# A change to a kernel

A Trainium2 kernel in Tile for eight cores. Each change is traced through the code before it is run; then its result is given, and at the end why.

## The inputs

From the reference program:

~~~python
D_MODEL = 1024
BATCH = 1
SEQ = 512
DEPTH = 2
CHUNK = 64
N_META = 16
BLOCK_Q = 128
N_PAD = BLOCK_Q - N_META
N_MIXERS = 2
D_FF = 2816
RMS_EPS = 1e-6
NEG_INF = -1e30
DA_HEADS = 8
DA_HEAD_DIM = D_MODEL // DA_HEADS // 2
DA_V_DIM = 2 * DA_HEAD_DIM
DA_QK_WIDTH = DA_HEADS * 2 * DA_HEAD_DIM
DA_IN_WIDTH = 2 * DA_QK_WIDTH + DA_HEADS * DA_V_DIM
GLA_HEADS = 4
GLA_KEY_WIDTH = D_MODEL // 2
GLA_VAL_WIDTH = D_MODEL
GLA_DK = GLA_KEY_WIDTH // GLA_HEADS
GLA_DV = GLA_VAL_WIDTH // GLA_HEADS
GLA_GATE_RANK = 16
GLA_GATE_NORM = 16.0
GLA_IN_WIDTH = 2 * GLA_KEY_WIDTH + 2 * GLA_VAL_WIDTH + GLA_GATE_RANK
N_A = (DEPTH + 1) // 2
N_B = DEPTH // 2
kernel_name = "hybrid_diffattn_gla_macaron"
_drawn_inputs = setup_float32
def setup_float32(seed: int = 0) -> dict:
    key = jax.random.key(0)
    ks = jax.random.split(key, 24)
    nrm = lambda k, shape, fan_in: jax.random.normal(k, shape, jnp.float32) * fan_in ** -0.5
    gain = lambda k, shape: 1.0 + 0.02 * jax.random.normal(k, shape, jnp.float32)
    return {
        "x": jax.random.normal(ks[0], (BATCH, SEQ, D_MODEL), jnp.float32),
        "meta": jax.random.normal(ks[1], (N_META, D_MODEL), jnp.float32),
        "ffn1_norm": gain(ks[2], (DEPTH, D_MODEL)),
        "ffn1_w_in": nrm(ks[3], (DEPTH, D_MODEL, 2 * D_FF), D_MODEL),
        "ffn1_w_out": nrm(ks[4], (DEPTH, D_FF, D_MODEL), D_FF),
        "mix_norm": gain(ks[5], (DEPTH, D_MODEL)),
        "ffn2_norm": gain(ks[6], (DEPTH, D_MODEL)),
        "ffn2_w_in": nrm(ks[7], (DEPTH, D_MODEL, 2 * D_FF), D_MODEL),
        "ffn2_w_out": nrm(ks[8], (DEPTH, D_FF, D_MODEL), D_FF),
        "da_w_in": nrm(ks[9], (N_A, D_MODEL, DA_IN_WIDTH), D_MODEL),
        "da_lambda": 0.1 * jax.random.normal(ks[10], (N_A, 4, DA_HEAD_DIM), jnp.float32),
        "da_subln": gain(ks[11], (N_A, DA_V_DIM)),
        "da_w_out": nrm(ks[12], (N_A, DA_HEADS * DA_V_DIM, D_MODEL), DA_HEADS * DA_V_DIM),
        "gla_w_in": nrm(ks[13], (N_B, D_MODEL, GLA_IN_WIDTH), D_MODEL),
        "gla_w_gate2": nrm(ks[14], (N_B, GLA_GATE_RANK, GLA_KEY_WIDTH), GLA_GATE_RANK),
        "gla_b_gate2": 0.1 * jax.random.normal(ks[15], (N_B, GLA_KEY_WIDTH), jnp.float32),
        "gla_norm": gain(ks[16], (N_B, GLA_DV)),
        "gla_w_out": nrm(ks[17], (N_B, GLA_VAL_WIDTH, D_MODEL), GLA_VAL_WIDTH),
        "final_norm": gain(ks[18], (D_MODEL,)),
    }
def setup_float32(seed=0):
    import zlib
    import numpy as np
    out = dict(_drawn_inputs(seed))
    spreads = {}
    factors = {'ffn1_norm': 3.421,
     'ffn2_norm': 5.683,
     'da_subln': 3.152,
     'gla_b_gate2': 2.676,
     'gla_norm': 6.579,
     'final_norm': 2.907}
    for name, (base, spread) in spreads.items():
        noise = np.random.default_rng([zlib.crc32(name.encode()), seed]).standard_normal(out[name].shape)
        drawn = base * np.exp(spread * noise) if base else spread * noise
        out[name] = __import__('jax').numpy.asarray(drawn.astype(out[name].dtype))
    for name, factor in factors.items():
        out[name] = (out[name] * factor).astype(out[name].dtype)
    return out
def setup_inputs():
    return {k: jnp.asarray(v).astype(jnp.bfloat16) for k, v in setup_float32(0).items()}
~~~

## The kernel

This version passes the check below. Parts that the changes do not touch are left out, as marked.

~~~python
from concourse import mybir
import concourse.bass as bass
from concourse.masks import make_identity
BF = mybir.dt.bfloat16
F32 = mybir.dt.float32
ACT = mybir.ActivationFunctionType
ALU = mybir.AluOpType
AX = mybir.AxisListType
ENG = mybir.EngineType
GROUPS = [list(range(8))]
CORES = ("core_a", "core_b", "hbm")
EPS = 1e-6
D, NT, FF, HC = 1024, 8, 2816, 352
PIECES = [(0, 128, 2), (128, 128, 0), (256, 128, 0), (384, 128, 0)]
LAM_INIT = 0.2
SHIFT = {
    "A0b": -2.5, "A1b": -2.2, "A1p": -2.2, "A2b": -2.2, "A3b": -2.2, "D0a": 0.8, "D0b": 1.1, "D0c": 0.7,
    "D1a": 1.5, "D1b": -1, "D1c": -5.9, "D1p": 3, "D2a": -0.1, "D2b": -2.3, "D2c": 5, "D2p": 3, "D3a": -1.1,
    "D3b": 0.6, "D3c": -0.7, "E0b": -0.8, "E0p": 0.3, "E1a": 1.1, "E1b": -0.8, "E1p": 2.6, "E2a": 0.3,
    "E2b": 2.4, "E2p": 1.6, "E3a": -2.8, "E3b": -1, "E3p": 2.9, "F0a": 2, "F0b": -5.2, "F0p": 1.3,
    "F1a": -0.1, "F1b": 1.9, "F2a": 2.1, "F2p": 1.3, "F3a": 3.4, "F3b": -0.7, "F3p": -0.5, "G0a": -3.2,
    "G0b": 0.4, "G0c": 0.4, "G0p": 0.2, "G1a": -0.1, "G1b": 0.5, "G1p": 0.2, "G2a": 0.1, "G2b": 0.4,
    "G2c": -0.5, "G2p": 0.2, "G3b": 0.4, "G3c": 0.5, "G3p": 0.2, "H0b": -0.5, "H1b": 0.6, "H1p": 3.7,
    "H2a": -0.1, "H2b": -2, "H2p": 3.3, "H3a": -0.9,
}
HK = ("00", "04", "10")
class Buf:
    def __init__(self, tmpl, slots=None, real=None, pre=(), psum=False):
        self.tmpl, self.slots, self.real, self.pre, self.psum = tmpl, slots, real, pre, psum
        self.slot, self.left = None, 0
        self.writers, self.readers, self.avail = {}, {}, {}
    def __getitem__(self, i):
        return View(self, (0,), self.pre + (("__getitem__", (i,), {}),), self.tmpl[i])
    def k(self, *keys):
        return Keyed(self, keys)
# ... lines 36 to 42 left out
class View:
# ... lines 44 to 52 left out
    def __getattr__(self, name):
        if name not in ("rearrange", "unsqueeze", "broadcast_to", "bitcast"):
# ... lines 55 to 68 left out
class Op:
    def __init__(self, eng, prio):
# ... lines 71 to 73 left out
        self.kind, self.next, self.at, self.part = None, None, 0.0, ""
# ... lines 75 to 84 left out
class Recorder:
# ... lines 86 to 90 left out
        self.tensor = Engine(self, "PE", nc.tensor)
# ... lines 92 to 100 left out
    def group(self, eng):
        return Group(self, eng)
# ... lines 103 to 154 left out
    def call(self, eng, dur, lat, reads, writes, fn, after=()):
# ... lines 156 to 168 left out
    def schedule(self):
# ... lines 170 to 194 left out
        slots, when, end = {}, {}, {}
        order, pool = [], None
# ... lines 197 to 284 left out
class Kernel:
# ... lines 286 to 296 left out
    def bank(self, cols=512, dt=F32):
        tmpl, _ = self.shape_of([128, 512 if dt == F32 else 1024], dt)
        pre = (("__getitem__", (slice(None),), {}),) + ((("bitcast", (BF,), {}),) if dt == BF else ())
        return Buf(tmpl, slots=self.banks, pre=pre, psum=True)
    def tmp(self, shape, dt, tag, bufs=2):
        tmpl, n = self.shape_of(shape, dt)
        cl = self.classes.setdefault(tag, {"n": 0, "rows": 0, "dt": dt, "slots": [], "bufs": bufs})
        assert cl["dt"] == dt
        cl["n"], cl["rows"] = max(cl["n"], n), max(cl["rows"], shape[0])
        cl["slots"].extend([None] * (bufs - len(cl["slots"])))
        pre = (("__getitem__", ((slice(0, shape[0]), slice(0, n)),), {}),)
        if len(shape) > 2:
            names = "abc"[: len(shape) - 1]
            eq = f"p ({' '.join(names)}) -> p {' '.join(names)}"
            dims = dict(zip(names[1:], shape[2:]))
            pre += (("rearrange", (eq,), dims),)
            tmpl = tmpl.rearrange(eq, **dims)
        return Buf(tmpl, slots=cl["slots"], pre=pre)
# ... lines 315 to 322 left out
    def constants_first(self):
# ... lines 324 to 328 left out
        self.ident = c.tile([128, 128], BF, name="ident")
# ... lines 330 to 341 left out
        for nm, v in (("epsD", D * EPS), ("epsA", 128 * EPS), ("epsG", 256 * EPS)):
# ... lines 343 to 356 left out
    def gains_first(self):
# ... lines 358 to 361 left out
        self.gi = {}
        for i, nm in enumerate(("ffn1_norm", "mix_norm", "ffn2_norm")):
            for l in range(2):
                self.gi[nm, l] = 16 * i + 8 * l
        self.gi["final", 0] = 48
    def gains_first_apply(self):
        nc = self.nc
        gp = self.bank(128, BF)
        self.grow1 = self.pers(self.grow1, {0: 2.9})
        nc.tensor.transpose(gp[:, 0:16], self.grow1[:], self.ident[0:16, 0:16])
        nc.vector.tensor_scalar(out=self.g.k(0)[:, 0:16], in0=gp[:, 0:16], scalar1=32.0, scalar2=None, op0=ALU.mult)
    def gains(self):
        nc, c, ins = self.nc, self.cp, self.ins
        pid = self.pid
        self.grow2 = rows = c.tile([48, 128], BF, name="grow2")
        nc.vector.memset(rows[:], 0.0)
        view = lambda a: a.rearrange("l (k p) -> (l k) p", p=128)
        nc.sync.dma_start(out=rows[0:16, :], in_=view(ins["mix_norm"]))
        nc.sync.dma_start(out=rows[16:32, :], in_=view(ins["ffn2_norm"]))
        nc.sync.dma_start(out=rows[32:40, :], in_=ins["final_norm"].rearrange("(k p) -> k p", p=128))
        nc.sync.dma_start(out=rows[40:41, :], in_=ins["da_subln"][0:1, :])
        gview = ins["gla_norm"][0:1, :]
        nc.sync.dma_start(out=rows[41:42, :], in_=gview[:, bass.ds((pid % 2) * 128, 128)])
        self.lp = c.tile([128, 4, 64], BF, name="lp")
        nc.sync.dma_start(out=self.lp[:], in_=ins["da_lambda"][0].partition_broadcast(128))
    def gains_apply(self):
        nc = self.nc
        gp = self.bank(128, BF)
        self.grow2 = self.pers(self.grow2, {0: 14.0})
        nc.tensor.transpose(gp[:, 0:48], self.grow2[:], self.ident[0:48, 0:48])
# ... lines 392 to 395 left out
        ):
            nc.vector.tensor_scalar(out=self.g.k(1)[:, dst : dst + b - a], in0=gp[:, a:b], scalar1=v, scalar2=None, op0=ALU.mult)
        self.g_sub, self.g_gla = self.g.k(1)[:, 56:57], self.g.k(1)[:, 57:58]
    def lam_sums(self):
# ... lines 400 to 402 left out
        nc.vector.tensor_tensor(out=pr[:], in0=lp[:, 0::2, :], in1=lp[:, 1::2, :], op=ALU.mult)
        self.lsum = self.pers(c.tile([128, 2], F32, name="lsum"))
        nc.vector.tensor_reduce(out=self.lsum[:], in_=pr[:], axis=AX.X, op=ALU.add)
    def lam(self):
# ... lines 407 to 410 left out
        nc.vector.tensor_tensor(out=self.lamt[:], in0=e[:, 0:1], in1=e[:, 1:2], op=ALU.subtract)
        nc.vector.tensor_scalar(out=self.lamt[:], in0=self.lamt[:], scalar1=LAM_INIT, scalar2=None, op0=ALU.add)
        self.lamc = self.pers(c.tile([32, 1], F32, name="lamc"))
        nc.vector.tensor_scalar(out=self.lamc[:], in0=self.lamt[0:32, :], scalar1=-1.0, scalar2=None, op0=ALU.mult)
# ... lines 415 to 421 stand in the diff
            self.wt[nm, l] = b
            if self.scratch is None:
                self.scratch = t_[:]
                b.avail = {"t0": 6.5, "t1": 7.0, "w0": 9.0, "w1": 9.0, "w2": 9.0}
            wiv = lambda v: v[:, 0:5632].rearrange("p (k t h) -> p k t h", k=8, t=2)
            wov = lambda v: v[:, 5632:8704].rearrange("p (i d) -> p i d", i=3)
            wi, wo = wiv(t_[:]), wov(t_[:])
            src = ins[nm + "_w_in"][l].rearrange("(k p) (t h) -> p k t h", p=128, t=2)
            n = 4 if nm == "ffn1" and l == 0 else 2
            for t in range(2):
                for kk in range(0, 8, n):
                    self.loads.append((wi[:, kk : kk + n, t, :], src[:, kk : kk + n, t, bass.ds(pid * HC, HC)], b.k(f"t{t}")[:, 0:1]))
            so = ins[nm + "_w_out"][l]
# ... lines 435 to 440 stand in the diff
        daw = w.tile([128, 8, 3, 128], BF, name="daw")
        b = self.pers(daw)
        src = ins["da_w_in"][0].rearrange("(k p) (t h) -> p k t h", p=128, t=3)
        for t in range(3):
            self.loads.append((daw[:, :, t, :], src[:, :, t, bass.ds(pid * 128, 128)], b.k(t)[:, 0, 0, 0:1]))
# ... lines 446 to 448 left out
        self.loads.append((dawo[:], ins["da_w_out"][0], self.dawo[:, 0:1]))
        ffn("ffn2", 0)
        ffn("ffn1", 1)
        gw = w.tile([128, 8, 640 + 16], BF, name="glaw")
        b = self.pers(gw)
# ... lines 454 to 459 stand in the diff
            (256, 128, 512 + head * 128),
            (384, 128, 1024 + own * 128),
            (512, 128, 1024 + oth * 128),
            (640, 16, None),
        ):
            cols = slice(3072, 3088) if frm is None else bass.ds(frm, n)
            self.loads.append((gw[:, :, at : at + n], src[:, :, cols], b.k(at)[:, 0, 0:1]))
            self.gw.append(b.k(at)[:, :, at : at + n])
        gwo = w.tile([128, D], BF, name="glawo")
        self.gwo = self.pers(gwo)
        self.loads.append((gwo[:], ins["gla_w_out"][0], self.gwo[:, 0:1]))
        wg = w.tile([17, 128], BF, name="wg2")
        self.wg = self.pers(wg)
        self.loads.append((wg[0:16, :], ins["gla_w_gate2"][0], self.wg[:, 0:1]))
        self.loads.append((wg[16:17, :], ins["gla_b_gate2"][0:1, :], self.wg[:, 0:1]))
        ffn("ffn2", 1)
    def load(self, n):
        for dst, src, _ in self.loads[:n]:
            self.raw.sync.dma_start(out=dst, in_=src)
        del self.loads[:n]
    def load_rest(self, at, step):
        rec, raw = self.nc, self.raw
        rec.prio = -4.0
        for q, (dst, src, v) in enumerate(self.loads):
            def go(dst=dst, src=src):
# ... lines 485 to 489 left out
                raw.sync.dma_start(out=dst, in_=src)
            i = rec.call("DVE", 0.06, 3.0, [], [v], go)
            rec.ops[i].at = at + q * step
        self.loads = []
    def load_x(self, p, eng):
        x0, nx, m = PIECES[p]
        t = self.io.tile([128, D], BF, name=f"xt{p}")
        eng.dma_start(out=t[:], in_=self.ins["x"][0, x0 : x0 + nx, :])
        self.xt.append(self.pers(t, {0: (3.0, 8.3, 10.5, 11.5)[p]}))
# ... lines 499 to 502 left out
    def load_own(self, i):
        nc = self.nc
        x0, nx, m = PIECES[i]
        w = nx // 8
# ... lines 507 to 509 left out
        nc.sync.dma_start(out=t[m : m + w, :], in_=self.ins["x"][0, bass.ds(self.pid * w + x0, w), :])
        self.xin.append(self.pers(t, {0: 14.0}))
    def start(self, p):
        nc = self.nc
        x0, nx, m = PIECES[p]
        gi = self.gi["ffn1_norm", 0]
        hn = self.hn[p]
# ... lines 517 to 519 left out
        for i, (xt, rows, at, cnt) in enumerate(parts):
            xs = self.tmp([128, D], BF, "xs" if i == 0 else "xsm", 2 if i == 0 else 1)
            xss.append(xs)
            if i == 0:
                if m:
                    nc.vector.memset(v[:, 1:2], 1.0)
                nc.scalar.activation(xs[0:rows, :], xt[0:rows, :], ACT.Square, accum_out=v[0:rows, 0:1])
            else:
                nc.vector.scalar_tensor_tensor(
                    out=xs[0:rows, :], in0=xt[0:rows, :], scalar=1.0, in1=xt[0:rows, :], op0=ALU.mult, op1=ALU.mult, accum_out=v[0:rows, 1:2]
# ... lines 530 to 533 left out
        for i, (xt, rows, at, cnt) in enumerate(parts):
            xs = xss[i]
            nc.vector.tensor_scalar(out=xs[0:rows, :], in0=xt[0:rows, :], scalar1=v[0:rows, 2 + i : 3 + i], scalar2=None, op0=ALU.mult)
            for k0 in (0, 4) if i == 0 else (0,):
                nk = 4 if i == 0 else 8
                pt = self.bank(1024, BF)
                with nc.group("PE"):
                    for k in range(nk):
                        nc.tensor.transpose(pt[:, k * rows : (k + 1) * rows], xs[0:rows, (k0 + k) * 128 : (k0 + k + 1) * 128], self.ident[0:rows, 0:rows])
                ptv = pt[:, 0 : nk * rows].rearrange("p (k r f) -> p r k f", k=nk, r=8)
                hv = hn.k(f"{i}{k0}")
                if k0 == 0:
                    gb = self.g.k(0)[:, gi : gi + nk].unsqueeze(1).unsqueeze(3).broadcast_to([128, 8, nk, cnt])
                    nc.vector.tensor_tensor(out=hv[:, :, 0:nk, at : at + cnt], in0=ptv, in1=gb, op=ALU.mult)
                else:
                    with nc.group("ACT"):
                        for k in range(nk):
                            nc.scalar.activation(hv[:, :, k0 + k, at : at + cnt], ptv[:, :, k, :], ACT.Copy, scale=self.g.k(0)[:, gi + k0 + k : gi + k0 + k + 1])
    def own(self, p):
        nc = self.nc
        n = self.w[p]
        pt = self.bank(8 * n, BF)
        with nc.group("PE"):
            for k in range(8):
                nc.tensor.transpose(pt[:, k * n : (k + 1) * n], self.xin[p][:, k * 128 : (k + 1) * 128], self.ident[0:n, 0:n])
        nc.vector.tensor_copy(self.h[p][:], pt[:, 0 : 8 * n].rearrange("p (k n) -> p k n", k=8))
    def rsqrt(self, x, out, t, eps_tile, eps):
        nc = self.nc
        if self.lnexp:
            nc.scalar.activation(t, x, ACT.Ln, bias=eps_tile)
            nc.scalar.activation(out, t, ACT.Exp, scale=-0.5)
            return
        i32 = mybir.dt.int32
        rows, n = t.shape
        v = self.tmp([128, n], F32, "nv")[0:rows, :]
        u = self.tmp([128, n], F32, "nu")[0:rows, :]
        nc.vector.tensor_scalar(out=v, in0=x, scalar1=eps, scalar2=None, op0=ALU.add)
        nc.vector.tensor_scalar(
            out=t.bitcast(i32), in0=v.bitcast(i32), scalar1=-0.5, scalar2=float(0x5F3759DF), op0=ALU.mult, op1=ALU.add
        )
        for i in range(2):
            nc.vector.scalar_tensor_tensor(out=u, in0=t, scalar=-0.5, in1=t, op0=ALU.mult, op1=ALU.mult)
            nc.vector.tensor_tensor(out=u, in0=u, in1=v, op=ALU.mult)
            nc.vector.scalar_tensor_tensor(out=out if i else t, in0=u, scalar=1.5, in1=t, op0=ALU.add, op1=ALU.mult)
    def exchange(self, kind, dst, src, lat, body):
        rec = self.nc
        i = rec.call("POOL", 0.75, lat, [src], [dst], None)
        op = rec.ops[i]
        op.kind, op.ends, op.body = kind, (dst, src), body
        op.calls[0] = lambda: self.send(op)
    def send(self, op):
        tc = self.tc
        o, i = (real(v) for v in op.ends)
        if op.kind == "RS" or self.open is None:
            outs, ins = [o], [i] if op.kind == "RS" else []
            nxt = op.next if op.kind == "RS" and op.next is not None and op.next.kind == "AG" else None
            if nxt is not None:
                outs.append(real(nxt.ends[0]))
            cm = tc.collective(replica_groups=GROUPS, shared_outs=outs, shared_ins=ins, sems=len(outs), stream=f"s{self.blocks % 4}")
            self.blocks += 1
            cc = cm.__enter__()
            sem = cc.sems[0]
        else:
            cm, cc = self.open
            sem, nxt = cc.sems[1], None
        inc = op.body(cc, sem, o, i)
        cc.wait_inc(sem, inc, acquire=[o], **({"acquire_for_writing": [i]} if op.kind == "RS" else {}))
        self.open = (cm, cc) if nxt is not None else None
        if self.open is None:
            cm.__exit__(None, None, None)
    def gather(self, p, hs):
        send = lambda cc, s, o, i: cc.remote_dma_broadcast_einops(o, i, remote_sem=s, repeat="R p k f -> S p R k f")
        self.exchange("AG", self.hn[p].k(*HK)[:], hs[:], 1.9, send)
    def reduce(self, p, y):
        send = lambda cc, s, o, i: cc.remote_dma_broadcast_einops(o, i, remote_sem=s, reduce="R p S k f -> S p k f", op=ALU.add)
        self.exchange("RS", self.d[p][:], y.k(0, 1, 2)[:], 3.3, send)
    def post(self, p, y, coef, gi, last):
        nc, n = self.nc, self.w[p]
        self.reduce(p, y)
        h = self.h[p]
        nc.vector.scalar_tensor_tensor(out=h[:], in0=self.d[p][:], scalar=coef, in1=h[:], op0=ALU.mult, op1=ALU.add)
        sq = self.tmp([128, 8, n], BF, "sq")
        nc.scalar.activation(sq[:], h[:], ACT.Square)
        g = self.g.k(0 if gi < 16 else 1)[:, gi : gi + 8].unsqueeze(2).broadcast_to([128, 8, n])
# ... lines 618 to 620 left out
        hg = self.tmp([128, 8, n], F32, "hg")
        nc.vector.tensor_tensor(out=hg[:], in0=h[:], in1=g, op=ALU.mult)
        pm = self.bank()
        with nc.group("PE"):
            for k in range(8):
                nc.tensor.matmul(pm[:, 0:n], lhsT=self.ones[:], rhs=sq[:, k, :], start=k == 0, stop=k == 7)
        rs = self.tmp([128, n], F32, "rs")
        t = self.tmp([128, n], F32, "rt")
        self.rsqrt(pm[:, 0:n], rs[:], t[:], self.epsD[:], D * EPS)
        hs = self.tmp([128, 8, n], BF, "hs", 3)
        nc.vector.tensor_tensor(out=hs[:], in0=hg[:], in1=rs[:].unsqueeze(1).broadcast_to([128, 8, n]), op=ALU.mult)
        self.gather(p, hs)
    def emit_out(self, p, h, sq, g):
        nc, raw = self.nc, self.raw
        x0, nx, m = PIECES[p]
        w, n = nx // 8, self.w[p]
        hg = self.tmp([128, 8, n], BF, "hgb")
        nc.vector.tensor_tensor(out=hg[:], in0=h[:], in1=g, op=ALU.mult)
        pm = self.bank()
        with nc.group("PE"):
            for k in range(8):
                nc.tensor.matmul(pm[0:w, 0:1], lhsT=sq[:, k, m:n], rhs=self.ones[:, 0:1], start=k == 0, stop=k == 7)
        rs = self.tmp([w, 1], F32, "ors1")
        t = self.tmp([w, 1], F32, "ort1")
        if p == len(PIECES) - 1:
            nc.vector.tensor_scalar(out=t[:], in0=pm[0:w, 0:1], scalar1=D * EPS, scalar2=None, op0=ALU.add)
            nc.gpsimd.tensor_tensor(out=rs[:], in0=t[:], in1=self.mhalf[0:w, 0:1], op=ALU.pow)
        else:
            self.rsqrt(pm[0:w, 0:1], rs[:], t[:], self.epsD[:], D * EPS)
        o = self.tmp([w, D], BF, "o")
        for i in range(2):
            pt = self.bank(1024, BF)
            with nc.group("PE"):
                for k in range(4):
                    nc.tensor.transpose(pt[0:w, k * 128 : (k + 1) * 128], hg[:, 4 * i + k, m:n], self.ident[:])
            if i:
                nc.scalar.activation(o[:, 512:1024], pt[0:w, 0:512], ACT.Copy, scale=rs[:])
            else:
                nc.vector.tensor_scalar(out=o[:, 0:512], in0=pt[0:w, 0:512], scalar1=rs[:], scalar2=None, op0=ALU.mult)
        every = self.wt[("ffn1", "ffn2")[p % 2], 0].k("t0", "t1", "w0", "w1", "w2")[0:w, 0 : 8 * D].rearrange("p (r d) -> p r d", r=8)
        send = lambda cc, s, o, i: cc.remote_dma_broadcast_einops(o, i, remote_sem=s, repeat="R p f -> S p R f")
        self.exchange("AG", every, o[:], 1.6, send)
        out = self.out[0, x0 : x0 + nx, :].rearrange("(r p) d -> p r d", r=8)
        nc.call("SP", 0.4, 2.0, [every], [], lambda: raw.sync.dma_start(out=out, in_=real(every)))
    def proj(self, p, w, M=128, bank=None, at=0):
        nc, N = self.nc, 8 * self.w[p]
        b = self.bank() if bank is None else bank
        with nc.group("PE"):
            for k in range(8):
                nc.tensor.matmul(
# ... lines 671 to 676 stand in the diff
        groups = [list(range(m, min(m + per, 8))) for m in range(0, 8, per)]
        banks = [self.bank() for _ in groups]
        for ms, b in zip(groups, banks):
            if len(parts) == 1:
                break
            with nc.group("PE"):
                for j, m in enumerate(ms):
                    for i, (w, r) in enumerate(parts[:-1]):
                        nc.tensor.matmul(b[:, j * N : j * N + N], lhsT=w(m), rhs=r, start=i == 0 and j == 0, stop=False, skip_group_check=True)
        for q, (ms, b) in enumerate(zip(groups, banks)):
            with nc.group("PE"):
                for j, m in enumerate(ms):
                    w, r = parts[-1]
                    nc.tensor.matmul(
                        b[:, j * N : j * N + N], lhsT=w(m), rhs=r, start=len(parts) == 1 and j == 0, stop=True, skip_group_check=True
                    )
            src = b[:, 0 : len(ms) * N].rearrange("p (j s f) -> p s j f", j=len(ms), s=8)
            keys = (q, 2) if q == 1 and len(groups) == 2 else (q,)
            dst = y.k(*keys)[:, :, ms[0] : ms[0] + len(ms), :]
            if q % 2:
                nc.scalar.copy(dst, src)
            else:
                nc.vector.tensor_copy(dst, src)
    def silu(self, out, g, shape):
        nc = self.nc
        if not self.lnexp:
            nc.scalar.activation(out, g, ACT.Silu)
            return
        c = self.tmp([128, shape[1]], F32, "sc")
        e = self.tmp([128, shape[1]], F32, "se")
        c, e = c[0 : shape[0], :], e[0 : shape[0], :]
        nc.vector.tensor_scalar(out=c, in0=g, scalar1=-60.0, scalar2=None, op0=ALU.max)
        nc.scalar.activation(e, c, ACT.Exp, scale=-1.0)
        nc.scalar.activation(e, e, ACT.Ln, bias=1.0)
        nc.scalar.activation(e, e, ACT.Exp, scale=-1.0)
        nc.vector.tensor_tensor(out=out, in0=c, in1=e, op=ALU.mult)
# ... lines 713 to 731 stand in the diff
        nc = self.nc
        x0, nx, m = PIECES[p]
        n = self.w[p]
        P = xdst.shape[0]
        src = b[0:P, :].rearrange("p (r f) -> p r f", r=8)
        s = 1.0 if scale is None else scale
        nc.scalar.activation(xdst.rearrange("p (r f) -> p r f", r=8), src[:, :, m:n], ACT.Copy, scale=s)
        if m:
            nc.vector.tensor_scalar(
                out=mdst.rearrange("p (r f) -> p r f", r=8), in0=src[:, :, 0:m], scalar1=s, scalar2=None, op0=ALU.mult
            )
    def tokens(self, p):
        x0, nx, m = PIECES[p]
        res = [(0, 16)] if m else []
        return res + [(1 + x0 // 128 + j, 128) for j in range(nx // 128)]
    def da_setup(self):
        nc, c = self.nc, self.cp
        self.qx = c.tile([128, 512], BF, name="qx")
        self.kx = c.tile([128, 512], BF, name="kx")
        self.qm = c.tile([128, 32], BF, name="qm")
        nc.gpsimd.memset(self.qm[:], 0.0)
        self.km = c.tile([128, 16], BF, name="km")
        self.v = c.tile([128, 5, 128], BF, name="vv")
        self.vx = c.tile([128, 512], BF, name="vx")
        self.vm = c.tile([128, 128], BF, name="vm")
        nc.gpsimd.memset(self.vm[:], 0.0)
# ... lines 758 to 760 left out
        for b in range(1, 5):
            t = c.tile([128, b * 128 + 128], BF, name=f"ab{b}")
            nc.gpsimd.memset(t[:, b * 128 :], 0.0)
            self.ab.append(self.pers(t))
    def mixers_wrap(self):
        for nm in ("qx", "kx", "qm", "km", "v", "vx", "vm", "pm", "glr", "gq", "kvx", "kvm"):
            setattr(self, nm, self.pers(getattr(self, nm)))
    def da(self, p):
        nc = self.nc
        x0, nx, m = PIECES[p]
        N, n = 8 * self.w[p], self.w[p]
        W = self.daw
        xs = slice(x0, x0 + nx)
        b = p + 1
        nk = 128 * b
# ... lines 776 to 782 stand in the diff
        nc.vector.tensor_scalar(out=natural(self.qx.k(p)[:, xs]), in0=slots(qv, m, n), scalar1=0.125, scalar2=None, op0=ALU.mult)
        if m:
            for mp in range(2):
                h = slice(64 * mp, 64 * mp + 64)
# ... lines 787 to 793 stand in the diff
        nc.part = nc.part[:2] + "b"
        segs = [(0, tot)] if tot <= 512 else [(0, 512), (512, 16)]
        nseg = len(segs)
        banks = [[self.bank() for _ in segs] for _ in range(2)]
        nm = self.tmp([128, 2, 2], F32, "nmx")
        ls = self.tmp([128, 2, 2], F32, "ls")
        for mp in range(2):
            h = slice(64 * mp, 64 * mp + 64)
            qq = self.qx.k(p)[h, xs]
            b0 = banks[mp]
            nc.tensor.matmul(b0[0][:, 0:nk], lhsT=qq, rhs=self.kx.k(*range(p + 1))[h, 0:nk], start=True, stop=False, skip_group_check=True)
            nc.tensor.matmul(
                b0[0][:, nk - 64 : nk], lhsT=self.mq[h, :], rhs=self.mk[h, :], start=False, stop=True, skip_group_check=True
            )
            mo = nk if nseg == 1 else 0
            nc.tensor.matmul(b0[-1][:, mo : mo + 16], lhsT=qq, rhs=self.km[h, :], start=True, stop=True, skip_group_check=True)
        for mp in range(2):
            for i, (o, wd) in enumerate(segs):
                nc.vector.tensor_reduce(out=nm[:, mp, i : i + 1], in_=banks[mp][i][:, 0:wd], axis=AX.X, op=ALU.max, negate=True)
            if nseg == 2:
                nc.vector.tensor_tensor(out=nm[:, mp, 0:1], in0=nm[:, mp, 0:1], in1=nm[:, mp, 1:2], op=ALU.min)
        pts = [self.tmp([128, 528], BF, f"pt{mp}") for mp in range(2)]
        for mp in range(2):
            for i, (o, wd) in enumerate(segs):
                nc.scalar.activation(
                    pts[mp][:, o : o + wd], banks[mp][i][:, 0:wd], ACT.Exp, bias=nm[:, mp, 0:1], accum_out=ls[:, mp, i : i + 1]
                )
        if m:
            mb = self.bank()
            nc.tensor.matmul(mb[0:32, 0:16], lhsT=self.qm[:], rhs=self.km[:], start=True, stop=True, skip_group_check=True)
# ... lines 824 to 828 left out
        lr = self.tmp([128, 2], F32, "lrs")
        nc.vector.reciprocal(lr[:], ls[:, :, 0])
        nc.vector.tensor_scalar(
            out=pts[1][:, 0:tot], in0=pts[1][:, 0:tot], scalar1=lr[:, 1:2], scalar2=self.lamt[:], op0=ALU.mult, op1=ALU.mult
        )
        ab = self.ab[p]
        nc.vector.scalar_tensor_tensor(
            out=ab[:, 0:tot], in0=pts[0][:, 0:tot], scalar=lr[:, 0:1], in1=pts[1][:, 0:tot], op0=ALU.mult, op1=ALU.subtract
        )
        if m:
            nc.vector.reciprocal(mx[:, 2:3], mx[:, 1:2])
            nc.vector.tensor_scalar(
# ... lines 841 to 853 stand in the diff
        tw = (b + 1) * 128
        if m:
            nc.tensor.transpose(tp[:, tw : tw + 32], self.pm[:], self.ident[0:32, 0:32])
            tw += 32
# ... lines 858 to 860 left out
        if half < tw:
            aT2 = self.tmp([128, 256], BF, "aT2")
            nc.scalar.copy(aT2[:, 0 : tw - 384], tp[:, 384:tw])
        o = self.bank()
        for j in range(b + 1):
            vt = j + 1 if j < b else 0
            nc.tensor.matmul(
                o[:, 0:128], lhsT=self.v.k(max(vt - 1, 0))[:, vt, :], rhs=(aT if j < 3 else aT2)[:, j % 3 * 128 : j % 3 * 128 + 128], start=j == 0, stop=j == b, skip_group_check=True
            )
        if m:
            a0 = (b + 1) * 128
            for mp in range(2):
                nc.tensor.matmul(
                    o[:, 128:144], lhsT=self.v.k(0)[:, 0, :], rhs=aT[:, a0 + 16 * mp : a0 + 16 * mp + 16], start=mp == 0, stop=mp == 1,
                    skip_group_check=True,
# ... lines 876 to 881 left out
    def headnorm(self, p, sqs, o, gain, eps_tile):
        nc = self.nc
        x0, nx, m = PIECES[p]
        N, n = 8 * self.w[p], self.w[p]
        sm = self.bank()
        for q, sq in enumerate(sqs):
            nc.tensor.matmul(sm[:, 0:N], lhsT=self.ones[:], rhs=sq, start=q == 0, stop=q == len(sqs) - 1)
        t = self.tmp([128, N], F32, "ort")
        rs = self.tmp([128, N], F32, "ors")
        self.rsqrt(sm[:, 0:N], rs[:], t[:], eps_tile, None)
        on = self.tmp([128, N], BF, "on")
        onv = on[:].rearrange("p (r f) -> p r f", r=8)
        xv = lambda t: t[:, 0:nx].rearrange("p (r f) -> p r f", r=8)
        nc.vector.scalar_tensor_tensor(out=onv[:, :, m:n], in0=xv(o), scalar=gain, in1=xv(rs), op0=ALU.mult, op1=ALU.mult)
        if m:
            mv = lambda t: t[:, nx:N].rearrange("p (r f) -> p r f", r=8)
            nc.vector.scalar_tensor_tensor(out=onv[:, :, 0:m], in0=mv(o), scalar=gain, in1=mv(rs), op0=ALU.mult, op1=ALU.mult)
        return on
    def gla_setup(self):
        nc, c = self.nc, self.cp
        self.glr = c.tile([17, 528], BF, name="glr")
        nc.gpsimd.memset(self.glr[:], 1.0)
        self.gq = c.tile([128, 528], BF, name="gq")
        self.kvx = c.tile([128, 3, 512], BF, name="kvx")
        self.kvm = c.tile([128, 3, 128], BF, name="kvm")
        nc.gpsimd.memset(self.kvm[:], 0.0)
    def gla(self, p):
        nc = self.nc
        x0, nx, m = PIECES[p]
        N, n = 8 * self.w[p], self.w[p]
        W = self.gw
# ... lines 913 to 937 stand in the diff
        for zz, a_, _ in zs:
            nc.scalar.activation(a_, zz, ACT.Abs)
        for zz, a_, _ in zs:
# ... lines 941 to 947 stand in the diff
        oq = self.proj(p, W[1])
        self.proj(p, W[0], bank=oq, at=N)
        self.split(p, oq[:, 0:N], self.gq.k(p)[:, xs], self.gq.k(p)[:, 0:16], 128.0**-0.5)
        og = self.tmp([128, N], F32, "og")
        nc.vector.tensor_scalar(out=og[:], in0=oq[:, N : 2 * N], scalar1=-60.0, scalar2=None, op0=ALU.max)
# ... lines 953 to 964 stand in the diff
            nc.tensor.matmul(
                gs[:, 128 : 128 + len(chunks)], lhsT=ls[0:rows, i, :], rhs=self.ind[0:rows, 0 : len(chunks)], start=True, stop=True, skip_group_check=True
            )
            eg = self.tmp([128, 128], F32, "eg")
            nc.scalar.activation(eg[0:rows, :], gs[0:rows, 0:128], ACT.Exp)
# ... lines 970 to 972 left out
            nc.vector.tensor_tensor(out=kd[0:rows, :], in0=kb[0:rows, 0:128], in1=eg[0:rows, :], op=ALU.mult)
            vts.append(vv)
            kds.append(kd)
            dcs.append(dc)
        sl = self.tmp([128, N], F32, "sl")
        nc.scalar.activation(sl[:], og[:], ACT.Exp, scale=-1.0)
        nc.scalar.activation(sl[:], sl[:], ACT.Ln, bias=1.0)
        nc.scalar.activation(sl[:], sl[:], ACT.Exp, scale=-1.0)
        todo = []
        for i, (t, rows) in enumerate(toks):
            chunks = chunks_of(t)
            kvps = [self.bank() for _ in chunks]
            for ci, (r0, rn) in enumerate(chunks):
                nc.tensor.matmul(
                    kvps[ci][:, 0:256], lhsT=kds[i][r0 : r0 + rn, :], rhs=vts[i][r0 : r0 + rn, :], start=True, stop=True,
                    skip_group_check=True,
                )
            for ci, (r0, rn) in enumerate(chunks):
                src = kvps[ci][:, 0:256]
                S = self.tmp([128, 256], F32, "S", 3)
                if t == 0:
                    nc.vector.tensor_copy(S[:], src)
                else:
                    nc.vector.scalar_tensor_tensor(
                        out=S[:], in0=self.S[:], scalar=dcs[i][:, ci : ci + 1], in1=src, op0=ALU.mult, op1=ALU.add
                    )
                self.S = S
                Sb = self.tmp([128, 256], BF, f"Sb{len(todo)}")
                nc.scalar.copy(Sb[:], S[:])
                todo.append((Sb, 16 + (t - 1) * 128 + r0, r0, rn) if t else (Sb, 0, nx, rn))
        sil = self.tmp([128, N], F32, "sil")
        nc.vector.tensor_tensor(out=sil[:], in0=og[:], in1=sl[:], op=ALU.mult)
        nc.part = nc.part[:2] + "c"
        oo = self.bank()
        for Sb, qa, oa, rn in todo:
            for hb in range(2):
                nc.tensor.matmul(
                    oo[:, hb * N + oa : hb * N + oa + rn], lhsT=Sb[:, hb * 128 : hb * 128 + 128], rhs=self.gq.k(p)[:, qa : qa + rn], start=True, stop=True,
                    skip_group_check=True,
# ... lines 1012 to 1015 left out
        nc.vector.tensor_tensor(out=on[:], in0=on[:], in1=sil[:], op=ALU.mult)
        y = self.y[p]
        self.out_proj(p, y, [(lambda mm: self.gwo[:, mm * 128 : (mm + 1) * 128], on[:])])
    def run(self):
        tc, nc = self.tc, self.nc
        self.w = [m + nx // 8 for _, nx, m in PIECES]
        rec = self.nc
        raw = self.raw
        np_ = len(PIECES)
        self.lnexp, self.scratch, self.open, self.blocks = False, None, None, 0
        with (
# ... lines 1027 to 1030 left out
            tc.sbuf_pool(name="xch", bufs=1) as self.hp,
            tc.psum_pool(name="ps", bufs=1) as ps,
            tc.manual_schedule(engines={ENG.PE, ENG.Activation, ENG.DVE, ENG.Pool, ENG.SP}),
        ):
            self.banks = [ps.tile([128, 512], F32, name=f"bank{i}") for i in range(8)]
            each = lambda f: [self.pers(f(p)) for p in range(np_)]
            self.h = each(lambda p: self.cp.tile([128, 8, self.w[p]], F32, name=f"h{p}"))
            self.hn = each(lambda p: self.hp.tile([128, 8, 8, self.w[p]], BF, name=f"hn{p}"))
            self.y = each(lambda p: self.hp.tile([128, 8, 8, self.w[p]], BF, name=f"y{p}"))
            self.d = each(lambda p: self.hp.tile([128, 8, self.w[p]], BF, name=f"d{p}"))
            self.xt, self.xin = [], []
            self.load_x(0, raw.scalar)
            self.pid = raw.sync.partition_id()
            self.gains_first()
            self.weights()
# ... lines 1046 to 1064 left out
            warm = self.bank()
            with rec.group("PE"):
                for _ in range(48):
                    rec.tensor.matmul(warm[:, 0:128], lhsT=self.ones[:], rhs=self.ones[:], start=True, stop=True)
            rec.ops[-1].at = 3.0
# ... lines 1070 to 1079 left out
            after = {
                "A": (0.5, self.gi["mix_norm", 0]),
                "D": (1.0, self.gi["ffn2_norm", 0]),
                "E": (0.5, self.gi["ffn1_norm", 1]),
                "F": (0.5, self.gi["mix_norm", 1]),
                "G": (1.0, self.gi["ffn2_norm", 1]),
                "H": (0.5, self.gi["final", 0]),
# ... lines 1087 to 1119 left out
            order = rec.schedule()
# ... lines 1121 to 1126 left out
~~~

## The check

Each version is built for the chip and then run in the instruction-level simulator with its race detector on. The run must end, and the outputs must be finite and agree with the reference within bounds. A version can fail by a data race, a semaphore race, a deadlock, NaN or inf, wrong values, a read of memory that it has not written, or a refusal by the build. The simulator fills memory that was never written with NaN and refuses most reads of bytes that still belong to an earlier tile. Tile gives a tile its slot at its first write; tiles of one tag take their slots in the order in which the code first writes them, while other ready work may be reordered; a deadlock over slots is found when the kernel is built.

## Change 1, to the kernel above

~~~diff
--- before.py
+++ after.py
@@ -415,7 +415,7 @@
         nc.vector.memset(self.lamc[0:16, :], 1.0)
     def weights(self):
         w, ins, pid = self.wp, self.ins, self.pid
-        self.wi, self.wo, self.loads, self.wt = {}, {}, [], {}
+        self.wi, self.wib, self.wo, self.loads, self.wt = {}, {}, {}, [], {}
         def ffn(nm, l):
             t_ = w.tile([128, 5632 + 3072], BF, name=f"{nm}w{l}")
             b = self.pers(t_)
@@ -435,6 +435,7 @@
             self.loads.append((wo[:, 0, :], so[0:128, :], b.k("w0")[:, 0:1]))
             self.loads.append((wo[:, 1, :], so[128:256, :], b.k("w1")[:, 0:1]))
             self.loads.append((wo[0:96, 2, :], so[256:352, :], b.k("w2")[:, 0:1]))
+            self.wib[nm, l] = wiv(b.k("t0", "t1")[:])
             self.wi[nm, l] = [wiv(b.k(f"t{t}")[:]) for t in range(2)]
             self.wo[nm, l] = [wov(b.k(f"w{i}")[:]) for i in range(3)]
         ffn("ffn1", 0)
@@ -454,6 +455,7 @@
         src = ins["gla_w_in"][0].rearrange("(k p) h -> p k h", p=128)
         head, own, oth = pid // 2, pid, pid + 1 - (pid % 2) * 2
         self.gw = []
+        self.gwb = b.k(256, 384, 512, 640)[:, :, 256:656]
         for at, n, frm in (
             (0, 128, 2048 + own * 128),
             (128, 128, head * 128),
@@ -671,6 +673,13 @@
                     b[0:M, at : at + N], lhsT=w[:, k, :], rhs=self.hn[p].k(*HK)[:, :, k, :], start=k == 0, stop=k == 7, skip_group_check=True
                 )
         return b
+    def rows_proj(self, p, w, n):
+        nc = self.nc
+        b = self.bank()
+        with nc.group("PE"):
+            for k in range(8):
+                nc.tensor.matmul(b[:, 0:n], lhsT=self.hn[p].k(*HK)[:, :, k, :], rhs=w(k), start=k == 0, stop=k == 7, skip_group_check=True)
+        return b
     def out_proj(self, p, y, parts):
         nc, N, n = self.nc, 8 * self.w[p], self.w[p]
         per = 512 // N
@@ -713,19 +722,30 @@
     def ffn(self, nm, l, p):
         nc, N = self.nc, 8 * self.w[p]
         wi, wo = self.wi[nm, l], self.wo[nm, l]
-        acts = []
-        for i, M in enumerate((128, 128, 96)):
+        acts = {}
+        order = [(2, 96), (0, 128), (1, 128)]
+        for i, M in order:
+            a = self.tmp([128, N], BF, f"act{i}")
+            acts[i] = a
+            if i == 2 and not PIECES[p][2]:
+                b = self.rows_proj(p, lambda k: self.wib[nm, l][:, k, :, 256:352], 192)
+                sg = self.tmp([128, M], BF, "sgr")
+                self.silu(sg[:], b[:, 0:M], (128, M))
+                ar = self.tmp([128, M], BF, "actr")
+                nc.vector.tensor_tensor(out=ar[:], in0=sg[:], in1=b[:, M : 2 * M], op=ALU.mult)
+                pt = self.bank(1024, BF)
+                nc.tensor.transpose(pt[0:M, 0:N], ar[:], self.ident[:])
+                nc.scalar.copy(a[0:M, :], pt[0:M, 0:N])
+                continue
             b = self.proj(p, wi[0][:, :, 0, i * 128 : i * 128 + M], M)
             self.proj(p, wi[1][:, :, 1, i * 128 : i * 128 + M], M, b, N)
             sg = self.tmp([128, N], BF, "sg")
             self.silu(sg[0:M, :], b[0:M, 0:N], (M, N))
-            a = self.tmp([128, N], BF, f"act{i}")
             nc.vector.tensor_tensor(out=a[0:M, :], in0=sg[0:M, :], in1=b[0:M, N : 2 * N], op=ALU.mult)
-            acts.append(a)
         nc.part = nc.part[:2] + "b"
         parts = [
             ((lambda m, i=i, M=M: wo[i][0:M, i, m * 128 : (m + 1) * 128]), acts[i][0:M, :])
-            for i, M in enumerate((128, 128, 96))
+            for i, M in order
         ]
         self.out_proj(p, self.y[p], parts)
     def split(self, p, b, xdst, mdst, scale=None):
@@ -776,7 +796,7 @@
         tot = nk + 16
         q = self.proj(p, W[0])
         kk = self.proj(p, W[1])
-        vp = self.proj(p, W[2])
+        vp = self.proj(p, W[2]) if m else self.rows_proj(p, lambda k: W[2][:, k, :], 128)
         slots = lambda t, lo, hi: t.rearrange("p (r f) -> p r f", r=8)[:, :, lo:hi]
         natural = lambda t: t.rearrange("p (r f) -> p r f", r=8)
         qv = q[:, 0:N]
@@ -787,7 +807,9 @@
                 nc.vector.tensor_scalar(
                     out=natural(self.qm[h, 16 * mp : 16 * mp + 16]), in0=slots(qv[h, :], 0, m), scalar1=0.125, scalar2=None, op0=ALU.mult
                 )
-        for src, x_, m_ in ((kk, self.kx.k(p), self.km[:]), (vp, self.vx.k(p), self.vm[:, 0:16])):
+        if not m:
+            nc.scalar.copy(self.v.k(p)[:, b, :], vp[:, 0:128])
+        for src, x_, m_ in ((kk, self.kx.k(p), self.km[:]), (vp, self.vx.k(p), self.vm[:, 0:16]))[: 2 if m else 1]:
             nc.scalar.copy(natural(x_[:, xs]), slots(src[:, 0:N], m, n))
             if m:
                 nc.scalar.copy(natural(m_), slots(src[:, 0:N], 0, m))
@@ -841,13 +863,14 @@
                 out=self.pm[:, 0:16], in0=self.pm[:, 0:16], scalar1=mx[:, 2:3], scalar2=self.lamc[:], op0=ALU.mult, op1=ALU.mult
             )
         nc.part = nc.part[:2] + "c"
-        blocks = [0, b] if m else [b]
-        vb = self.bank(1024, BF)
-        for i, t in enumerate(blocks):
-            src = self.vm[:] if t == 0 else self.vx.k(p)[:, (t - 1) * 128 : t * 128]
-            nc.tensor.transpose(vb[:, i * 128 : (i + 1) * 128], src, self.ident[:])
-        nb = len(blocks)
-        nc.scalar.copy(self.v.k(p)[:, blocks[0] : blocks[0] + nb, :], vb[:, 0 : nb * 128].rearrange("p (b v) -> p b v", b=nb))
+        if m:
+            blocks = [0, b]
+            vb = self.bank(1024, BF)
+            for i, t in enumerate(blocks):
+                src = self.vm[:] if t == 0 else self.vx.k(p)[:, (t - 1) * 128 : t * 128]
+                nc.tensor.transpose(vb[:, i * 128 : (i + 1) * 128], src, self.ident[:])
+            nb = len(blocks)
+            nc.scalar.copy(self.v.k(p)[:, blocks[0] : blocks[0] + nb, :], vb[:, 0 : nb * 128].rearrange("p (b v) -> p b v", b=nb))
         tp = self.bank(1024, BF)
         for j in range(b + 1):
             nc.tensor.transpose(tp[:, j * 128 : (j + 1) * 128], ab[:, j * 128 : (j + 1) * 128], self.ident[:])
@@ -913,25 +936,34 @@
         xs = slice(16 + x0, 16 + x0 + nx)
         toks = self.tokens(p)
         chunks_of = lambda t: [(0, 64), (64, 64)] if t else [(0, 16)]
-        zb = self.proj(p, W[5], 16)
-        self.split(p, zb[0:16, 0:N], self.glr.k(p)[0:16, xs], self.glr.k(p)[0:16, 0:16])
-        kb_ = self.proj(p, W[2])
-        def keep(b, i, at):
-            v = b[:, at : at + N].rearrange("p (r f) -> p r f", r=8)
-            nc.vector.tensor_copy(self.kvx.k((p, i))[:, i, x0 : x0 + nx].rearrange("p (r f) -> p r f", r=8), v[:, :, m:n])
-            if m:
-                nc.vector.tensor_copy(self.kvm.k(i)[:, i, 0:16].rearrange("p (r f) -> p r f", r=8), v[:, :, 0:m])
-        keep(kb_, 0, 0)
         z = self.bank()
-        vb = self.bank()
-        for i in range(2):
-            self.proj(p, W[3 + i], bank=vb, at=i * N)
-            if i == 0:
-                for j, (t, rows) in enumerate(toks):
-                    c0 = 16 + (t - 1) * 128 if t else 0
-                    nc.tensor.matmul(
-                        z[0:rows, j * 128 : j * 128 + 128], lhsT=self.glr.k(p)[:, c0 : c0 + rows], rhs=self.wg[:], start=True, stop=True, skip_group_check=True
-                    )
+        if m:
+            zb = self.proj(p, W[5], 16)
+            self.split(p, zb[0:16, 0:N], self.glr.k(p)[0:16, xs], self.glr.k(p)[0:16, 0:16])
+            kb_ = self.proj(p, W[2])
+            def keep(b, i, at):
+                v = b[:, at : at + N].rearrange("p (r f) -> p r f", r=8)
+                nc.vector.tensor_copy(self.kvx.k((p, i))[:, i, x0 : x0 + nx].rearrange("p (r f) -> p r f", r=8), v[:, :, m:n])
+                if m:
+                    nc.vector.tensor_copy(self.kvm.k(i)[:, i, 0:16].rearrange("p (r f) -> p r f", r=8), v[:, :, 0:m])
+            keep(kb_, 0, 0)
+            vb = self.bank()
+            for i in range(2):
+                self.proj(p, W[3 + i], bank=vb, at=i * N)
+                if i == 0:
+                    for j, (t, rows) in enumerate(toks):
+                        c0 = 16 + (t - 1) * 128 if t else 0
+                        nc.tensor.matmul(
+                            z[0:rows, j * 128 : j * 128 + 128], lhsT=self.glr.k(p)[:, c0 : c0 + rows], rhs=self.wg[:], start=True, stop=True, skip_group_check=True
+                        )
+        else:
+            kvb = self.rows_proj(p, lambda k: self.gwb[:, k, :], 400)
+            lr = self.tmp([128, 16], BF, "glow")
+            nc.vector.tensor_copy(lr[:], kvb[:, 384:400])
+            lt = self.bank(1024, BF)
+            nc.tensor.transpose(lt[0:16, 0:N], lr[:], self.ident[:])
+            nc.scalar.copy(self.glr.k(p)[0:16, xs], lt[0:16, 0:N])
+            nc.tensor.matmul(z[:, 0:128], lhsT=self.glr.k(p)[:, xs], rhs=self.wg[:], start=True, stop=True, skip_group_check=True)
         ls = self.tmp([128, 2, 128], BF, "lsg")
         az = self.tmp([128, 2, 128], F32, "az")
         zs = [(z[0:rows, j * 128 : j * 128 + 128], az[0:rows, j, :], ls[0:rows, j, :]) for j, (t, rows) in enumerate(toks)]
@@ -941,7 +973,7 @@
             nc.scalar.activation(a_, a_, ACT.Exp, scale=-1.0)
         for zz, a_, _ in zs:
             nc.scalar.activation(a_, a_, ACT.Ln, bias=1.0)
-        for i in range(2):
+        for i in range(2 if m else 0):
             keep(vb, 1 + i, i * N)
         for zz, a_, l_ in zs:
             nc.vector.scalar_tensor_tensor(out=l_, in0=zz, scalar=0.0, in1=a_, op0=ALU.min, op1=ALU.subtract)
@@ -953,12 +985,12 @@
         nc.part = nc.part[:2] + "b"
         vts, kds, dcs = [], [], []
         for i, (t, rows) in enumerate(toks):
-            kb = self.bank(1024, BF)
-            for j in range(3):
+            kb = self.bank(1024, BF) if m else kvb
+            for j in range(3 if m else 0):
                 src = self.kvx.k((p, j))[:, j, (t - 1) * 128 : t * 128] if t else self.kvm.k(j)[:, j, :]
                 nc.tensor.transpose(kb[:, j * 128 : (j + 1) * 128], src, self.ident[:])
             vv = self.tmp([128, 256], BF, "gv")
-            nc.vector.tensor_copy(vv[0:rows, :], kb[0:rows, 128:384])
+            (nc.vector.tensor_copy if m else nc.scalar.copy)(vv[0:rows, :], kb[0:rows, 128:384])
             chunks = chunks_of(t)
             gs = self.bank()
             nc.tensor.matmul(gs[0:rows, 0:128], lhsT=self.suf[0:rows, 0:rows], rhs=ls[0:rows, i, :], start=True, stop=True, skip_group_check=True)
~~~

### Trace

1. Hunks in order.
- weights: a new dict `self.wib`; per FFN weight a view under keys "t0","t1".
- `self.gwb`: view of `glaw`, keys 256, 384, 512, 640, columns 256:656.
- `rows_proj`: one bank, 8 matmuls, with `hn` as stationary operand.
- `ffn`: order 2, 0, 1; for pieces without meta tokens block 2 goes by `rows_proj`, new tags `sgr` and `actr`, a transpose and a copy to `act2`.
- `da`: `vp` by `rows_proj` when m is 0, copied straight to `v`; the loop over (kk, vp) is cut to kk; the `vb` transposes run only with m.
- `gla`: with m as before; without m, one bank `kvb` of 400 columns, tag `glow`, a transpose into `lt`, a copy to `glr`, one z matmul; `keep` only with m; `kb = kvb`; the `vv` copy goes to ACT.

2. `wib`. `wiv` takes 5632 columns as k=8, t=2, h=352 (8·2·352 = 5632). `[:, k, :, 256:352]` is [128, 2, 96], 192 values in the order gate 0:96, up 96:192. The loads fill `wi[:, kk:kk+n, t, :]` and mark `b.k(f"t{t}")`, so both halves are written under the keys `wib` reads. In the first weight `avail` also has "t0" and "t1". `emit_out` later reuses these tiles under the keys t0, t1, w0 to w2, so the new readers share keys with that overwrite. Closed.

3. `gwb`. The list places k at 256, own v at 384, other v at 512 and the low-rank gate at 640 (16 wide). Columns 256:656 are 128·3+16 = 400. The four keys are those of the loads `b.k(at)`. Is `b` still the `glaw` buffer there? `b = self.pers(gw)` comes just before and nothing printed between rebinds it. 400 fp32 are 1600 bytes, under the 2048-byte bank. Closed.

4. `rows_proj`. `lhsT=self.hn[p].k(*HK)[:, :, k, :]`. For p = 1, 2, 3, w = 0+128/8 = 16, so `hn` is [128, 8, 8, 16] and the slice is [128, 8, 16], 128 stationary columns. Is a stationary operand with two free dims legal? The Trainium skill's SBUF page says an operand takes partitions from dim 0 and each later dim is an element step along the partition, with such steps measured for the stationary operand too. Here the steps are 128 and 1, inside the row. Output row r·16+f: `load_own` takes token x0 + pid·16 + f, so rows are tokens in natural order. k = 0 has start, k = 7 has stop, the bank is whole and private, so `first_mm` clears no other group's bits. The key set HK is the one `proj` reads. Closed.

5. `ffn`, p = 1, i = 2. Bank b [128, 0:192]. `silu(sg[:], b[:, 0:96], (128, 96))`: under `lnexp` the temporaries `sc` and `se` are [128, 96] views of existing tags; otherwise one Silu. The multiply has in0 in SBUF and in1 = `b[:, 96:192]` in PSUM: one PSUM input, legal. `ar` is [128, 96] BF, fully written. Transpose: out `pt[0:96, 0:128]`, in [128, 96], identity [128, 128], both dtypes BF; 128 columns, an even count, unit step. The copy fills `a[0:96, :]`, exactly what `acts[2][0:M, :]` reads. Both ends are on legal engines: PE writes PSUM, ACT reads it.

6. Is the reordering safe in `out_proj`? Parts are now 2, 0, 1. The `start` test is `i == 0 and j == 0` by enumerate, so it falls on part 2's first matmul of each bank; at N = 128, per = 4, the other three column groups find their bits cleared and overwrite. Part 2 has K = 96 with all M = 128 output rows, so it covers the same output as the others. The last part (block 1) has stop. The lambdas bind i and M by default, and `wo[i][0:M, i, ...]` indexes by block number, not by position. p = 0: N = 8·18 = 144, per = 3, groups 3, 3, 2; the same reasoning. Closed.

7. `act2` is requested before its writer. Each block's tag is its own (`act0`, `act1`, `act2`), and a piece asks once per tag, so the earlier request cannot put two tiles of one tag out of step. `sg` is now asked twice for pieces 1 to 3, with `sgr` once.

8. `da`, p = 1: b = 2. `vp[:, 0:128]` is [token, v], copied to `v.k(1)[:, 2, :]`. The removed path transposed `vx` [v, token] into the same slot under the same key. Reader: j = 1, vt = 2, key max(1, 0) = 1. Last, p = 3: b = 4, slot 4 of 5, key 3. For j = b, vt = 0, key 0, slot 0, written by p = 0, which keeps `blocks = [0, 1]`. Does anything printed still read `vx` for p ≥ 1? Only the `vb` block, now under m, and m is nonzero just for p = 0. Lines 858-860 are left out; no printed line needs `blocks` or `nb` later.

9. `gla`, p = 1: x0 = 128, xs = 144:272, toks = [(2, 128)]. `kvb[:, 384:400]` goes to `lr` [128, 16]; the transpose gives `lt[0:16, 0:128]`; the copy lands in `glr.k(1)[0:16, 144:272]`. Row 16 is the ones of `gla_setup`, whose memset covers all 17 rows before wrapping. The z matmul has K = 17 against `wg`; c0 was 16+(2-1)·128 = 144, the same columns. z is [128, 128], read through `zs` with j = 0 only.

10. `kb = kvb`: 0:128 is k, 128:384 own and other v, as the three transposes laid out before; now fp32 rather than bf16, so slightly more precise. `vv` is an ACT copy from PSUM; `kd` takes `kb` from PSUM and `eg` from SBUF: one PSUM input. Is `keep` or `vb` used unbound? `range(2 if m else 0)` is empty for p ≥ 1. `kvx` and `kvm` are read only inside `range(3 if m else 0)`. Closed.

11. Can banks be held in a circle? `kvb` lives from part a into part b until `kd`. `kd` needs `eg`, from `gs`, from `ls`, from z, all of the same piece; no other piece's S lies in the chain, so progress needs a bank for `lt`, z and `gs`. Other holders in `da` and `ffn` drain by operations of their own piece. The scheduler body (170-284) is left out, so its slot policy cannot be checked; the printed dependencies show no circle.

12. Ordering on shared banks. Every new access goes through `self.bank()` Bufs and recorded ops, as views with keys; ACT's `vv` copy and DVE's `kd` both read `kvb`. A same-bank simultaneous read by two engines is a collision by the PSUM page of the skill. Does anything order them? Under Tile, same-bank pairs of two engines within a tensor are serialised, and `psum=True` marks these Bufs; DVE and ACT also shared banks in `emit_out` style code. No unordered access is shown.

13. Space: `sgr` and `actr` at 2·192 bytes each, `glow` 2·32: 832 bytes per partition. The total cannot be formed.

14. Weighing: shapes, token order, keys and start flags all agree. The riskiest new access is `kvb`, held across parts and read by two engines; it is closed by its recorded readers and by `kd` depending only on its own piece. A left-over risk is bank pressure in the unseen scheduler. The forecast is a pass.

Verdict before the run: it passes the check (chance of passing: 86 in 100).

### Result

The version was refused by the build.

~~~text
AssertionError: matmul: the stationary operand (lhsT) lowers to [[1024, 128], [128, 8], [1, 16]], which must be a [K, M] pattern with exactly one free dimension (got 3 dims including the partition dim); slice or rearrange lhsT so its free dims merge (the compiler back end: "RHS AP can only have one free dimension")
~~~

## Trying a fix

The build refuses `lhsT=self.hn[p].k(*HK)[:, :, k, :]` in `rows_proj`. For pieces 1 to 3 `hn` is [128, 8, 8, 16], so one rank steps 8 * 16 = 128 elements while its tokens cover only 16: the pattern is [128, 8], [1, 16] and cannot merge. The 1024 is the tile's row. `proj` passes the same slice as `rhs`, the moving operand, so the change set the refusal off by making it stationary. Step 4 checked that the steps stay inside the row, not that the stationary operand has one free dimension. A repair that keeps the tokens in the stationary operand has to supply 128 of them with one step for each `k`. A copy of `hn` in the order k, rank, token does so at the one place all three callers share, and leaves the exchange layout alone.

~~~diff
--- before.py
+++ after.py
@@ -676,8 +676,10 @@
     def rows_proj(self, p, w, n):
         nc = self.nc
+        ht = self.tmp([128, 8, 128], BF, "hnt")
+        nc.vector.tensor_copy(ht[:].rearrange("p k (r f) -> p k r f", r=8), self.hn[p].k(*HK)[:].rearrange("p r k f -> p k r f"))
         b = self.bank()
         with nc.group("PE"):
             for k in range(8):
-                nc.tensor.matmul(b[:, 0:n], lhsT=self.hn[p].k(*HK)[:, :, k, :], rhs=w(k), start=k == 0, stop=k == 7, skip_group_check=True)
+                nc.tensor.matmul(b[:, 0:n], lhsT=ht[:, k, :], rhs=w(k), start=k == 0, stop=k == 7, skip_group_check=True)
         return b
     def out_proj(self, p, y, parts):
~~~

`ht[:, k, :]` is 128 adjacent elements, one free dimension, and column r * 16 + f is still token x0 + r * 16 + f. The copy is a recorded read of `hn`, and `y` depends on it through the matmuls, so the next gather into `hn` stays behind it. New risks are 2 * 2048 = 4096 bytes per partition for `hnt`, whose fit is likely but not summable here, and a later fault of the change that this refusal hid. Both weigh little. Chance of passing: 85 in 100.

The patched version passed the check.

The patched version passes the check and was not run on a chip. The patch cures the fault for the check: the stationary operand is now one run of 128 elements, and the direct row projections of the change stay. It gives up reading `hn` in place: each `rows_proj` call first waits for a DVE copy and holds a slot of `hnt`. Storing `hn` with `k` innermost would be another place to mend.

## Why change 1 failed

The rule that decides the case comes from the build's message: the `lhsT` of a matmul without `perf_mode=DoubleRow`, as here, may have one free dimension only after merging. Two free dims count as one where the outer step equals the inner count times the inner step; here that would be 16·1 = 16, and the rank step is larger. Before the change the slice stood only in `proj` as `rhs`, which builds with it, and the `lhsT` there was a weight slice with one free dim.

On a chip. The build refuses this version, so no program exists and nothing reaches a chip.

The trace in hindsight. Step 4 went wrong. It derived the right steps, "Here the steps are 128 and 1, inside the row", asked whether two free dims are legal, and closed on the SBUF page. What that page says concerns which partitions a later step reaches; its stationary measurement does not show that the builder takes several free dims in `lhsT`. Whether the dims merge was never tested. Every `lhsT` printed in full in the passing kernel has one free dim (`w[:, k, :]`, `self.ones[:]`, `self.gwo[:, mm * 128 : (mm + 1) * 128]`), so the operand was of a new form, though the printed code does not state the limit.

Step 12 was wrong to name `emit_out` as a place where DVE and ACT share a bank: each half there asks for its own `pt = self.bank(1024, BF)`, one read by DVE and the other by ACT. It also leaned on Tile's own serialisation without asking whether that holds under `tc.manual_schedule`. Neither point made the fault; the patched version keeps those `kvb` readers and passes.

To carry over. When a change gives a matmul without `perf_mode=DoubleRow` a new `lhsT`, for instance a tile that was the moving operand before, write out the lowered steps and counts of the `lhsT` slice and check that its free dims merge into one (outer step = inner count × inner step).
